# A change to a kernel

A Trainium2 kernel in Tile. Each change is traced through the code before it is run; then its result is given, and at the end why.

## The inputs

From the reference program:

~~~python
D_MODEL = 2048
BATCH = 1
SEQ = 256
DEPTH = 1
N_META = 16
CHUNK = 128
PAD_FRONT = CHUNK - N_META
A_HEADS = D_MODEL // 256
A_QK_DIM = 64
A_V_DIM = 128
D_A = A_HEADS * A_V_DIM
R_HEADS = D_MODEL // 512
R_QK_DIM = 128
R_V_DIM = 256
D_R = R_HEADS * R_V_DIM
D_MIX = D_A + D_R
COL_SIZES = (A_HEADS * 2 * A_QK_DIM, A_HEADS * 2 * A_QK_DIM, D_A,
             R_HEADS * R_QK_DIM, R_HEADS * R_QK_DIM, D_R, D_R)
SPLITS = tuple(int(s) for s in np.cumsum(COL_SIZES)[:-1])
D_IN = int(sum(COL_SIZES))
D_FF = 256 * math.ceil(8 * D_MODEL / 3 / 256)
CONV_W = 3
EPS = 1e-6
NEG_INF = -1e30
kernel_name = "hymba_diffattn_retnet_convffn"
_drawn_inputs = setup_inputs
def setup_inputs(seed: int = 0) -> dict:
    key = jax.random.key(seed)
    ks = jax.random.split(key, 14)
    f32 = jnp.float32
    nrm = lambda k, shape, s: jax.random.normal(k, shape, f32) * s
    return {
        "x": nrm(ks[0], (BATCH, SEQ, D_MODEL), 1.0),
        "meta_tokens": nrm(ks[1], (N_META, D_MODEL), 1.0),
        "attn_norm": 1.0 + nrm(ks[2], (DEPTH, D_MODEL), 0.02),
        "w_in": nrm(ks[3], (DEPTH, D_MODEL, D_IN), D_MODEL ** -0.5),
        "lambda_qk": nrm(ks[4], (DEPTH, 4, A_QK_DIM), 0.1),
        "attn_subln": 1.0 + nrm(ks[5], (DEPTH, A_V_DIM), 0.02),
        "ret_norm": 1.0 + nrm(ks[6], (DEPTH, R_V_DIM), 0.02),
        "w_out": nrm(ks[7], (DEPTH, D_MIX, D_MODEL), D_MIX ** -0.5),
        "ffn_norm": 1.0 + nrm(ks[8], (DEPTH, D_MODEL), 0.02),
        "w_gate": nrm(ks[9], (DEPTH, D_MODEL, D_FF), D_MODEL ** -0.5),
        "w_up": nrm(ks[10], (DEPTH, D_MODEL, D_FF), D_MODEL ** -0.5),
        "conv_w": nrm(ks[11], (DEPTH, CONV_W, D_FF), CONV_W ** -0.5),
        "w_down": nrm(ks[12], (DEPTH, D_FF, D_MODEL), D_FF ** -0.5),
        "final_norm": 1.0 + nrm(ks[13], (D_MODEL,), 0.02),
    }
def setup_inputs(seed=0):
    import zlib
    import numpy as np
    out = dict(_drawn_inputs(seed))
    spreads = {}
    factors = {'lambda_qk': 21.643,
     'attn_subln': 12.785,
     'ret_norm': 19.211,
     'ffn_norm': 4.448,
     'final_norm': 7.68}
    for name, (base, spread) in spreads.items():
        noise = np.random.default_rng([zlib.crc32(name.encode()), seed]).standard_normal(out[name].shape)
        drawn = base * np.exp(spread * noise) if base else spread * noise
        out[name] = __import__('jax').numpy.asarray(drawn.astype(out[name].dtype))
    for name, factor in factors.items():
        out[name] = (out[name] * factor).astype(out[name].dtype)
    return out
~~~

## The kernel

This version passes the check below. Parts that the changes do not touch are left out, as marked.

~~~python
import math
from contextlib import ExitStack, nullcontext
import numpy as np
import concourse.bass as bass
import concourse.tile as tile
from concourse import mybir
from concourse._compat import with_exitstack
F32 = mybir.dt.float32
F32R = mybir.dt.float32r
BF16 = mybir.dt.bfloat16
I32 = mybir.dt.int32
AF = mybir.ActivationFunctionType
ALU = mybir.AluOpType
AX = mybir.AxisListType
PSUM = bass.MemoryType.PSUM
P = 128
D = 2048
KT = D // P
META = 16
SEQ = 256
T = META + SEQ
Q0 = META - 2
NQ = T - Q0
QT = NQ // 3
TW = 288
TV = 288
XO = 32 - META
GO = 30
GW = 544
GL = 288
KB = [(0, Q0 + QT), (Q0 + QT, Q0 + 2 * QT), (Q0 + 2 * QT, T)]
AH = 8
RH = 4
FF = 5632
NF = FF // P
NB = 4
NW = 512
RPAD = (112, 96, 96)
EPS = 1e-6
FMAX = float(np.finfo(np.float32).max)
LAM_INIT = 0.8 - 0.6 * math.exp(-0.3 * 0)
HK = KT // 2
HOLD = 6
NS = 14
KP = 2 * NS
NPL = (NF - KP) // 2
LEAD = [(4, 6), (2, HOLD + 2)]
PARTS = ("d", "u", "c", "t")
ROOMS = (0, 1, "2a", "2b", "3a", "3b")
RSEQ = [("y", 0), ("g", 0), ("y", 1), ("g", 1), ("y", 2), ("y", 3), ("g", 2), ("g", 3)]
def spread(tiles):
    return [(t, i) for t in tiles for i in range(t.shape[1])]
class Halves:
    def __init__(self, tiles, off, width):
        self.at, self.off, self.width = spread(tiles), off, width
    def __getitem__(self, ix):
        t, i = self.at[ix[1]]
        c = ix[2] if len(ix) > 2 else slice(0, self.width)
        return t[ix[0], i, c.start + self.off:c.stop + self.off]
class Rows:
    def __init__(self, tiles):
        self.tiles = tiles
    def __getitem__(self, ix):
        return self.tiles[ix[1]][(ix[0],) + ix[2:]]
class Packed:
    def __init__(self, tiles):
        self.at = spread(tiles)
    def cols(self, k, b, e):
        t, i = self.at[k]
        return t[:, i, b:e]
    def hi(self, k):
        return self.cols(k, GO, GL)
    def lows(self, k):
        return self.cols(k, GO - 2, GO), self.cols(k, GL, GW)
def down_order():
    out = []
    for g in range(2):
        plain = [("w", 2 * g + j, b) for j in range(2) for b in range(NPL)]
        parts = [("s", p, q) for p in range(NS) for q in PARTS]
        lead, tail = LEAD[g]
        mid = plain[lead:len(plain) - tail]
        seq = plain[:lead]
        n = len(mid) // 2
        at = {len(PARTS) * ((i + 1) * NS // (n + 1)): mid[2 * i:2 * i + 2] for i in range(n)}
        for i, part in enumerate(parts):
            seq += at.get(i, []) + [part]
        out.append(seq + plain[len(plain) - tail:])
    return out
@with_exitstack
def trunk_kernel(ctx, tc, a, out):
    nc = tc.nc
    V, S, PE = nc.vector, nc.scalar, nc.tensor
    cp = ctx.enter_context(tc.tile_pool(name="const", bufs=1))
    big = ctx.enter_context(tc.tile_pool(name="big", bufs=1))
    wp = ctx.enter_context(tc.tile_pool(name="wts", bufs=1))
    sp = ctx.enter_context(tc.tile_pool(name="small", bufs=2))
    dp = ctx.enter_context(tc.tile_pool(name="dram", bufs=1, space=bass.MemoryType.DRAM))
    xs = [big.tile([P, HK * n // 2, TW], F32R, tag=f"act{i}", name=f"x{i}")
          for i, n in zip(ROOMS, (2, 2, 1, 1, 1, 1))]
    xhi, xlo = Halves([xs[0], *xs[2:4]], XO, T), Halves([xs[1], *xs[4:]], XO, T)
    chunks = []
    for j in range(4):
        chunks.append(a["w_first"][j])
    for j in range(44):
        chunks.append(a["w_in"][j])
    for j in range(16):
        chunks.append(a["w_out"][j])
    for j in range(NF):
        chunks.append(a["w_gate"][j])
        chunks.append(a["w_up"][j])
    nw = len(chunks)
    keep = tc.keep_in_program_order
    entries = [(c, h) for c in range(len(chunks)) for h in range(2)]
    order = down_order()
    mixed = {}
    for g, seq in enumerate(order):
        ids = {}
        for kind, x, y in seq:
            key = (kind, x, y // 2 if kind == "w" else None)
            if key not in ids:
                ids[key] = len(chunks)
                if kind == "s":
                    mixed[len(chunks)] = len(mixed)
                    chunks.append(a["w_mix"][g, x])
                else:
# ... lines 126 to 135 left out
    def behind():
        while pending:
            pending.pop(0)[1]()
    def load(c):
        turn = (c - nw) % 5 if c >= nw else 0
        if turn == 3:
            t = pools["dn"].tile([P, D], F32, tag="sraw", name=f"raw{c}")
        elif turn == 4:
            t = big.tile([P, D], F32, tag="act1", name=f"raw{c}")
        else:
            t = wp.tile([P, D], F32, tag="raw", bufs=3, name=f"raw{c}")
        if c in mixed:
            g, p = divmod(mixed[c], NS)
            n = mixed[c]
            if not n:
                pools["fa"], pools["fb"] = [big.tile([P, 9 * P], F32R, tag="act2" + i,
# ... lines 152 to 158 left out
            sw = big.tile([P, 2 * NW], F32, tag="act3" + "ab"[n % 2], name=f"sw{g}_{p}")
            w, sd, td = a["w_mix"][g, p], pools["sd"][p], pools["td"][g, p]
            keep(nc.sync.dma_start(out=t[:, :2 * NW], in_=w[:, :2 * NW]))
            keep(nc.sync.dma_start(out=t[:, 2 * NW:], in_=td[:, NW:]))
            behind()
            if n % 3 < 2:
                keep(nc.sync.dma_start(out=f6[:, :6 * P].bitcast(F32), in_=sd))
            else:
                for i in range(2):
                    keep(nc.sync.dma_start(out=sf[i].bitcast(F32),
                                           in_=sd[:, 3 * i * P:3 * (i + 1) * P]))
            pools["sf"][g, p] = sf
            pools["sw"][g, p] = sw
            def fill():
                keep(nc.sync.dma_start(out=sw[:, :NW], in_=w[:, 2 * NW:3 * NW]))
                keep(nc.sync.dma_start(out=sw[:, NW:], in_=td[:, :NW]))
            pending.append((c, fill))
            if not n:
                behind()
        else:
            ins = nc.sync.dma_start(out=t, in_=chunks[c])
            if c >= nw:
                keep(ins)
                behind()
        raw[c] = t
    def prep(hf):
        c, s = entries[hf]
        held = len(entries) - 1 - hf
        if held < 2:
            hi, lo = [big.tile([P, 1024], F32R, tag=f"act{2 + held}{i}", name=f"end{held}{i}")
                      for i in "ab"]
        elif c >= nw and (hf - 2 * nw) % 4 == 3:
            wx = big.tile([P, 2 * 1024], F32R, tag="act0", name=f"wx{hf}")
            hi, lo = wx[:, :1024], wx[:, 1024:]
        else:
            hi = wp.tile([P, 1024], F32R, tag="whi", bufs=3, name=f"whi{hf}")
            lo = wp.tile([P, 1024], F32R, tag="wlo", bufs=3, name=f"wlo{hf}")
        pin = keep if hf >= 2 * nw + 4 else (lambda ins: ins)
        def halves(src, b, e):
            with tc.high_priority() if 8 < hf < 16 else nullcontext():
                pin(S.copy(out=hi[:, b:e], in_=src))
                pin(V.tensor_tensor(out=lo[:, b:e], in0=src, in1=hi[:, b:e].bitcast(F32),
                                    op=ALU.subtract))
        if c in mixed:
            g, p = divmod(mixed[c], NS)
            if s == "d":
                halves(raw[c][:, :2 * NW], 0, 2 * NW)
                pin(V.tensor_tensor(out=raw[c][:, :NW], in0=raw[c][:, :NW],
                                    in1=raw[c][:, 2 * NW:3 * NW], op=ALU.subtract))
            elif s == "u":
                halves(raw[c][:, 2 * NW:], 0, 2 * NW)
            elif s == "c":
                if pending and pending[0][0] == c:
                    behind()
                halves(pools["sw"][g, p], 0, 2 * NW)
            else:
                halves(raw[c][:, :NW], 0, NW)
        else:
            halves(raw[c][:, s * 1024:(s + 1) * 1024], 0, 1024)
        pairs[hf] = (hi, lo)
        if s in (1, PARTS[-1]):
            raw.pop(c)
    def ahead(hf):
        deep = hf >= 2 * nw
        while state["dma"] < len(chunks) and opens[state["dma"]] <= hf + (6 if deep else 4):
            if state["dma"] in mixed and not deep:
                break
            load(state["dma"])
            state["dma"] += 1
        while state["prep"] < len(entries) and state["prep"] <= hf + (3 if deep else 2):
            prep(state["prep"])
            state["prep"] += 1
    def rsqrt(x, shape, pool, tag, o=None, tags=None):
        tags = tags or (tag + "i", tag + "t", tag + "o")
        i = pool.tile(shape, I32, tag=tags[0], name=tag + "i")
        V.tensor_scalar(out=i, in0=x.bitcast(I32), scalar1=1, scalar2=None,
                        op0=ALU.logical_shift_right)
        V.tensor_scalar(out=i, in0=i, scalar1=-1, scalar2=0x5F3759DF,
                        op0=ALU.mult, op1=ALU.add)
        y = i.bitcast(F32)
        t = pool.tile(shape, F32, tag=tags[1], name=tag + "t")
        if o is None:
            o = pool.tile(shape, F32, tag=tags[2], name=tag + "o")
# ... lines 242 to 248 left out
    pp = early.enter_context(tc.tile_pool(name="early", bufs=1))
    epad = pp.tile([P, 48], F32, name="epad")
    V.memset(epad, 0.0)
    ones = pp.tile([P, P], F32, name="ones")
    V.memset(ones, 1.0 / D)
    cpad = cp.tile([P, 160], F32, name="cpad")
    V.memset(cpad, 0.0)
    onesr = pp.tile([P, P], F32R, name="onesr")
    V.memset(onesr.bitcast(F32), 1.0)
    warm = pp.tile([P, 512], BF16, name="warm")
    V.memset(warm, 0.0)
    rstd1 = pp.tile([P, T], F32, name="rstd1")
    rstd2 = cp.tile([P, NQ], F32, name="rstd2")
    ps1 = ctx.enter_context(tc.tile_pool(name="ps1", bufs=1, space=PSUM))
    def misc(name):
        return ps1.tile([P, 512], F32, tag="misc", bufs=3, name=name)
    psx = ps1.tile([P, 2, 512], F32, tag="sc", bufs=1, name="psx")
# ... lines 266 to 268 left out
    junk0 = pp.tile([P, 1], F32, name="junk0")
    V.tensor_copy(out=junk0, in_=wps[:, 0:1])
    first = [ps1.tile([P, 512], F32, tag="mm", bufs=3, name=f"mm{i}") for i in range(3)]
    first.append(misc("mm3"))
    FN = [(Q0, NQ), (0, T), (0, T), (Q0, NQ)]
    with tc.tile_pool(name="start", bufs=2) as st:
        acc = st.tile([P, 4, T], F32, name="acc", bufs=1)
        xrs, rws = [], []
        for c in range(4):
            xr = st.tile([P, 4, T + 1], F32, tag="xr", bufs=4, name=f"xr{c}")
            if c < 3:
                rw = wp.tile([P, D], F32, tag="raw", bufs=3, name=f"raw{c}")
            else:
                rw = big.tile([P, D], F32, tag="htok0", name="raw3")
            cuts = [[(b, b + 1) for b in range(4)], [(0, 1), (1, 2), (2, 4)]][c] if c < 2 else [
                (0, 2), (2, 4)]
            for b, e in cuts:
                lead = c == 0 and b == 0
                (nc.scalar if lead else nc.sync).dma_start(
                    out=xr[:, b:e], in_=a["x"][:, 4 * c + b:4 * c + e])
# ... lines 289 to 293 left out
        for c in range(4):
            xr, rw = xrs[c], rws[c]
            for half in range(2):
                whi = wp.tile([P, 1024], F32R, tag="whi", bufs=3, name=f"whi{2 * c + half}")
                wlo = wp.tile([P, 1024], F32R, tag="wlo", bufs=3, name=f"wlo{2 * c + half}")
                for jj in range(2):
# ... lines 300 to 303 left out
                    V.scalar_tensor_tensor(out=xlo[:, k], in0=xr[:, j, :T], scalar=xg,
                                           in1=xhi[:, k].bitcast(F32),
                                           op0=ALU.mult, op1=ALU.subtract)
                    fine = c == 0 or c == 1 and half == 0
                    if fine or jj == 0:
                        n = 512 if fine else 1024
# ... lines 310 to 324 left out
        for c in range(4):
            if c == 0:
                S.activation(out=acc, in_=xrs[c][:, :, :T], func=AF.Square)
            else:
                sq = st.tile([P, 4, T], F32, tag="sq", name=f"sq{c}")
# ... lines 330 to 333 left out
        with tc.high_priority():
# ... lines 335 to 338 left out
            eps = st.tile([P, 1], F32, name="eps", bufs=1)
            V.memset(eps, EPS)
            ms = st.tile([P, T], F32, name="ms", bufs=1)
            rt = st.tile([P, T], F32, name="r1t", bufs=1)
# ... lines 343 to 350 left out
    def const(name, shape, pool=cp):
        t = pool.tile(shape, F32, name="c_" + name)
        nc.sync.dma_start(out=t, in_=a[name])
        return t
    lq = pp.tile([P, 4, 64], F32, name="lq")
# ... lines 356 to 362 left out
    nlam = cp.tile([P, 1], F32, name="nlam")
    sub8 = cp.tile([P, 1], F32, name="sub8")
    def lam_task():
        lqp = pp.tile([P, 2, 64], F32, name="lqp")
        V.tensor_tensor(out=lqp, in0=lq[:, 0:4:2], in1=lq[:, 1:4:2], op=ALU.mult)
        lam = pp.tile([P, 2], F32, name="lam")
        V.tensor_reduce(out=lam, in_=lqp, axis=AX.X, op=ALU.add)
        S.activation(out=lam, in_=lam, func=AF.Exp)
        V.scalar_tensor_tensor(out=nlam, in0=lam[:, 1:2], scalar=-LAM_INIT, in1=lam[:, 0:1],
                               op0=ALU.add, op1=ALU.subtract)
        V.tensor_scalar(out=sub8, in0=sub, scalar1=1.0 - LAM_INIT, scalar2=None, op0=ALU.mult)
# ... lines 374 to 387 left out
    nop = lambda: None
    def pump(n):
        for _ in range(n):
            if side:
                side.pop(0)()
    def unit(idx):
        if idx < 6:
            return misc(f"mm{idx}")
        if idx == 6:
            return psx[:, 1]
        return ps1.tile([P, 512], F32, tag="mm", bufs=3, name=f"mm{idx}")
    def steps(idx, pumps):
        for half in range(2):
            hf = 2 * idx + half
            ahead(hf)
            whi, wlo = pairs.pop(hf)
            for kk in range(HK):
                yield half * HK + kk, whi[:, kk * P:(kk + 1) * P], wlo[:, kk * P:(kk + 1) * P]
                if kk == HK // 2 - 1 or kk == HK - 1:
                    pump(pumps)
    def gemm(idx, hi, lo, t0, n, pumps):
        if idx < 4:
            return first[idx]
        ps = unit(idx)
        for k, wh, wl in steps(idx, pumps):
            xh = hi[:, k, t0:t0 + n]
            xl = lo[:, k, t0:t0 + n]
            PE.matmul(ps[:, :n], wh, xh, start=(k == 0), stop=False)
            PE.matmul(ps[:, :n], wh, xl, start=False, stop=False)
            PE.matmul(ps[:, :n], wl, xh, start=False, stop=(k == KT - 1))
        return ps
    def gemm_q(idx, src, pumps):
        ps = unit(idx)
        for k, wh, wl in steps(idx, pumps):
            PE.matmul(ps[:, :NQ + 2], wh, src.cols(k, GO - 2, GL), start=(k == 0), stop=False)
            PE.matmul(ps[:, 4:NQ + 2], wh, src.cols(k, GL, GW), start=False, stop=False)
            PE.matmul(ps[:, 2:NQ + 2], wl, src.hi(k), start=False, stop=(k == KT - 1))
        edge = sp.tile([P, 2], F32, tag="edge", name=f"edge{idx}")
        S.copy(out=edge, in_=ps[:, 0:2])
        V.tensor_tensor(out=ps[:, 2:4], in0=ps[:, 2:4], in1=edge, op=ALU.add)
        return ps[:, 2:NQ + 2]
    def gemm_t(idx, src):
        ps = unit(idx)
        for k, wh, wl in steps(idx, 0):
            if k == KT - 1:
                PE.matmul(ps[:, :SEQ], wl, src.cols(k, GO + 2, GL), start=False, stop=False)
            PE.matmul(ps, wh, src.cols(k, GO + 2, GW), start=(k == 0), stop=(k == KT - 1))
            if k < KT - 1:
                PE.matmul(ps[:, :SEQ], wl, src.cols(k, GO + 2, GL), start=False, stop=False)
        return ps
    with ExitStack() as p1:
        yp = p1.enter_context(tc.tile_pool(name="y", bufs=1))
        ap_ = p1.enter_context(tc.tile_pool(name="att", bufs=2))
        ys = Packed([yp.tile([P, KT, GW], F32R, name="ys")])
        def row_rstd(ss, width, name):
            m = sp.tile([QT, 3], F32, tag="ms3", name=name)
            fin = sp.tile([QT, 3], F32, tag="fin3", name=name + "f")
            V.tensor_scalar(out=m, in0=ss, scalar1=1.0 / width, scalar2=EPS,
                            op0=ALU.mult, op1=ALU.add)
            V.tensor_scalar(out=fin, in0=m, scalar1=FMAX, scalar2=None, op0=ALU.is_le)
            V.tensor_scalar(out=m, in0=m, scalar1=FMAX, scalar2=None, op0=ALU.min)
            r = rsqrt(m, [QT, 3], sp, "r3")
            V.tensor_tensor(out=r, in0=r, in1=fin, op=ALU.mult)
            return r
        klz = big.tile([P, 2, 2, T], F32R, tag="htok1", name="klz")
# ... lines 453 to 456 left out
        def turned(v, vb, hv, c):
            V.transpose(out=vb, in_=v)
            for i in range(4):
                d = c * P + i * 32
                nc.sync.dma_start(
                    out=hv[:, d:d + 32].rearrange("(b t) f -> t b f", t=32),
                    in_=vb[i * 32:(i + 1) * 32].rearrange("t (b f) -> t b f", f=32))
        def rows(vt, hv):
            nc.sync.dma_start(out=vt[:RPAD[0], 0], in_=hv[:RPAD[0]])
            one = hv[KB[1][0]:KB[1][0] + RPAD[1]]
            two = bass.AP(tensor=one.tensor, offset=one.offset,
                          ap=[list(one.ap[0]), [QT * one.ap[0][0], 2], list(one.ap[1])])
            nc.sync.dma_start(out=vt[:RPAD[1], 1:3], in_=two)
        def att_tasks(h, qf, kf, q, k, hv):
# ... lines 471 to 473 left out
            vt = ap_.tile([P, 3, P], F32, tag="vt", name=f"vt{h}")
            at = [ap_.tile([P, 3 - j, QT], F32, tag=f"at{j}", name=f"at{h}_{j}")
                  for j in range(3)]
            bias = ap_.tile([QT, 3, T], F32, tag="bias", bufs=1, name=f"bias{h}")
            def parted():
                pin = keep if h < 2 else (lambda ins: ins)
                for m in range(2):
                    hs, os = slice(m * 64, m * 64 + 64), slice(64 - m * 64, 128 - m * 64)
                    S.copy(out=q[hs, m], in_=qf[hs])
                    pin(V.tensor_tensor(out=q[os, m], in0=qf[hs], in1=q[hs, m].bitcast(F32),
                                        op=ALU.subtract))
                    S.copy(out=k[0][hs, m], in_=kf[hs])
                    pin(V.tensor_copy(out=k[0][os, m], in_=kf[hs]))
                    pin(V.tensor_tensor(out=k[1][hs, m], in0=kf[hs],
                                        in1=k[0][hs, m].bitcast(F32), op=ALU.subtract))
            def prelude():
                S.activation(out=bias, in_=base, func=AF.Copy, scale=slope)
            yo = ap_.tile([QT, 3, P], F32, tag="yo", name=f"yo_{h}")
            ss = sp.tile([QT, 3], F32, tag="ss3", name=f"ss{h}")
            def scores(i):
                def f():
                    nk = KB[i][1]
                    ps = ps1.tile([P, 2, 512], F32, tag="sc", bufs=1, name=f"sc{h}_{i}")
# ... lines 497 to 502 left out
                    t = ap_.tile([QT, 2, T], F32, tag="t", name=f"t{h}_{i}")
                    nm = sp.tile([QT, 2], F32, tag="nm", name=f"nm{h}_{i}")
# ... lines 505 to 509 left out
                    e = ap_.tile([QT, 2, T], F32, tag="e", name=f"e{h}_{i}")
                    sm = sp.tile([QT, 2], F32, tag="sm", name=f"sm{h}_{i}")
# ... lines 512 to 519 left out
                    A = ap_.tile([QT, T], F32, tag="A", bufs=3, name=f"A{h}_{i}")
# ... lines 521 to 524 left out
            def vload():
                rows(vt, hv)
            def atr():
                pa = [misc(f"pa{h}_0"), misc(f"pa{h}_1")]
                for j, (b, e) in enumerate(KB):
                    for i in range(j, 3):
                        c = (i - j) * QT + (j == 1) * NQ
                        PE.transpose(pa[j // 2][:e - b, c:c + QT], As[i][:, b:e],
                                     idt[:QT, :QT])
                for j, (b, e) in enumerate(KB):
                    c = (j == 1) * NQ
                    (V.tensor_copy if j else S.copy)(
                        out=at[j][:e - b].rearrange("p a b -> p (a b)"),
                        in_=pa[j // 2][:e - b, c:c + (3 - j) * QT])
            def av():
                ps = misc(f"po{h}")
                for i in range(3):
                    for j in range(i + 1):
# ... lines 543 to 552 left out
            def ytr():
                ps = misc(f"py{h}")
                for i in range(3):
                    PE.transpose(ps[:, i * QT:(i + 1) * QT], yo[:, i], idt[:QT, :QT])
                split(ys, h, ps[:, :NQ], sub8)
            def values():
                av()
                while late:
                    late.pop()()
                late.append(ytr)
            return [parted, prelude, scores(0), scores(1), nop, scores(2), vload, nop, atr,
                    nop, values, nop]
        def ret_tasks(r, k, q, hv):
            dt_ = ap_.tile([P, 2, NQ], F32, tag="t", name=f"dk_{r}")
# ... lines 567 to 569 left out
            sd = [ap_.tile([P, (3 - j) * QT], F32, tag=f"at{j}", name=f"sd{r}_{j}")
                  for j in range(3)]
            vt = ap_.tile([P, 3, 2 * P], F32, tag="q2", name=f"rvt{r}")
            st = {}
            def scores():
                pr = [misc(f"rs{r}_0"), misc(f"rs{r}_1")]
                for j, (b, e) in enumerate(KB):
                    n, d = (3 - j) * QT, (j == 1) * NQ
                    PE.matmul(pr[j // 2][:e - b, d:d + n], k[:, b:e], q[:, j * QT:],
                              start=True, stop=True)
                for j, (b, e) in enumerate(KB):
                    n, d = (3 - j) * QT, (j == 1) * NQ
                    V.tensor_tensor(out=sd[j][:e - b], in0=pr[j // 2][:e - b, d:d + n],
                                    in1=dk[j], op=ALU.mult)
            def vtr():
                rows(vt, hv)
            def av():
                y = st["y"] = ps1.tile([P, 2, 512], F32, tag="sc", bufs=1, name=f"ro{r}")
# ... lines 588 to 593 left out
                for c in range(2):
                    q_ = ap_.tile([P, NQ], F32, tag="A", bufs=3, name=f"rsq{r}_{c}")
# ... lines 596 to 599 left out
            def stats():
                m = ap_.tile([P, NQ], F32, tag="rm", bufs=1, name=f"rm{r}")
                V.tensor_tensor(out=m, in0=st[0], in1=st[1], op=ALU.add)
                mh = ap_.tile([P, NQ], F32R, tag="sl0", name=f"rmh{r}")
                ml = ap_.tile([P, NQ], F32R, tag="at0", name=f"rml{r}")
# ... lines 605 to 612 left out
            def scale():
                for c in range(2):
                    t = ap_.tile([P, NQ], F32, tag="rt", bufs=4, name=f"rt{r}_{c}")
                    V.tensor_tensor(out=t, in0=st["y"][:, c, :NQ], in1=st["r"], op=ALU.mult)
                    yn[r, c] = t
            return [scores, vtr, *[nop] * (7 if r < RH - 1 else 5), av, nop, stats, scale]
        yn = {}
        def gate_task(r, c, g):
            def f():
                kt = AH + 2 * r + c
                t = yn.pop((r, c))
                V.scalar_tensor_tensor(out=t, in0=t, scalar=rn[:, c:c + 1], in1=g,
                                       op0=ALU.mult, op1=ALU.mult)
                split(ys, kt, t)
            return f
# ... lines 628 to 630 left out
        for h in range(AH):
            q = ap_.tile([P, NQ], F32, tag="q", name=f"q{h}")
            k = ap_.tile([P, T], F32, tag="k", name=f"k{h}")
            v = ap_.tile([P, TV], F32, tag="v", name=f"v{h}")
# ... lines 635 to 642 left out
            hv = dp.tile([TV, P], F32, name=f"hv{h}")
            turned(v, ap_.tile([P, TV], F32, tag="g0", name=f"vb{h}"), hv, 0)
            idx += 3
            q2 = ap_.tile([P, 2, NQ], F32R, tag="q2", name=f"q2_{h}")
            k2 = ap_.tile([P, 2, T], F32R, tag="k2", name=f"k2_{h}")
            kl = klz[:, h % 2]
            side.extend(att_tasks(h, q, k, q2, (k2, kl), hv))
        for kind, r in RSEQ:
            if kind == "g":
                for c in range(2):
                    g = ap_.tile([P, TV], F32, tag=f"g{c}", name=f"rg{r}_{c}")[:, :NQ]
# ... lines 654 to 659 left out
            k = ap_.tile([P, T], F32, tag="k", name=f"rk{r}")
            q = ap_.tile([P, NQ], F32, tag="q", name=f"rq{r}")
            ps = gemm(idx, xhi, xlo, 0, T, 1)
            V.tensor_tensor(out=k, in0=ps[:, :T], in1=rk_, op=ALU.mult)
            ps = gemm(idx + 1, xhi, xlo, Q0, NQ, 1)
            V.tensor_tensor(out=q, in0=ps[:, :NQ], in1=rq_, op=ALU.mult)
            vb = ap_.tile([P, 2, TV], F32, tag="k2", name=f"rvb{r}")
            hv = dp.tile([TV, 2 * P], F32, name=f"rhv{r}")
            for c in range(2):
                v = ap_.tile([P, TV], F32, tag="e" if c else "v", name=f"rv{r}_{c}")
                nc.gpsimd.memset(v[:, T:], 0.0)
                ps = gemm(idx + 2 + c, xhi, xlo, 0, T, 1)
                V.tensor_tensor(out=v[:, :T], in0=ps[:, :T], in1=rk_, op=ALU.mult)
                turned(v, vb[:, c], hv, c)
            idx += 4
            side.extend(ret_tasks(r, k, q, hv))
        pump(len(side))
        gs = Packed([big.tile([P, KT * n // 8, GW], F32R, tag=f"act{i}", name=f"g{i}")
                     for i, n in zip(ROOMS, (2, 2, 1, 1, 1, 1))])
        hd = dp.tile([SEQ, D], F32, name="hd")
        acc2 = yp.tile([P, NQ], F32, name="acc2")
        for j in range(KT):
            xr = ap_.tile([P, TV], F32, tag="g0", name=f"xres{j}")[:, :NQ]
            nc.sync.dma_start(out=xr, in_=a["x"][:, j, Q0:T])
            ps = gemm_q(idx + j, ys, 1)
            hT = ap_.tile([P, TV], F32, tag="g1", name=f"hT{j}")[:, :NQ]
            V.tensor_tensor(out=hT, in0=ps[:, :NQ], in1=xr, op=ALU.add)
            if j == 0:
                S.activation(out=acc2, in_=hT, func=AF.Square)
            else:
                sq = ap_.tile([P, NQ], F32, tag="rt", bufs=4, name=f"hsq{j}")
                S.activation(out=sq, in_=hT, func=AF.Square)
                V.tensor_tensor(out=acc2, in0=acc2, in1=sq, op=ALU.add)
            split(gs, j, hT, g2[:, j:j + 1])
            hb = ap_.tile([P, SEQ], F32, tag="t", name=f"hb{j}")
            V.transpose(out=hb, in_=hT[:, 2:])
            for i in range(4):
                c = j * P + i * 32
                nc.sync.dma_start(
                    out=hd[:, c:c + 32].rearrange("(b t) f -> t b f", t=32),
                    in_=hb[i * 32:(i + 1) * 32].rearrange("t (b f) -> t b f", f=32))
        pump(len(side))
        ps = misc("pr2")
        PE.matmul(ps[:, :NQ], ones, acc2, start=True, stop=True)
        m2 = yp.tile([P, NQ], F32, name="m2")
        V.tensor_scalar(out=m2, in0=ps[:, :NQ], scalar1=EPS, scalar2=None, op0=ALU.add)
        rsqrt(m2, [P, NQ], yp, "r2", rstd2)
        idx += KT
    early.close()
    with ExitStack() as p2:
        fp = p2.enter_context(tc.tile_pool(name="ff", bufs=1))
        fhi = fp.tile([P, NF, SEQ], F32R, name="fhi")
        flo = fp.tile([P, NF, SEQ], F32R, name="flo")
        p3 = ExitStack()
        fw = p3.enter_context(tc.tile_pool(name="fw", bufs=2))
        sd = [dp.tile([P, 6 * P], F32, name=f"sd{p}") for p in range(NS)]
        us = {}
        td = {}
        staged = []
        halfs = []
        order_g = [(g, p) for g in range(2) for p in range(NS)]
        def stage():
            n = len(td) + len(staged)
            if n < len(order_g):
                t = big.tile([P, 4, NW], F32, tag=f"htok{n % 2}", name=f"ts{n}")
                g, p = order_g[n]
                keep(nc.gpsimd.dma_start(out=t.rearrange("p a c -> p (a c)"),
                                         in_=a["w_mix"][g, p]))
                staged.append((g, p, t))
        def sums():
            g, p, t = staged.pop(0)
            keep(V.tensor_tensor(out=t[:, 3], in0=t[:, 0], in1=t[:, 3], op=ALU.subtract))
            keep(V.tensor_tensor(out=t[:, 2], in0=t[:, 3], in1=t[:, 2], op=ALU.add))
            keep(V.tensor_tensor(out=t[:, 1], in0=t[:, 1], in1=t[:, 2], op=ALU.subtract))
            o = td[g, p] = dp.tile([P, 3 * NW], F32, name=f"td{g}_{p}")
            keep(nc.gpsimd.dma_start(out=o, in_=t[:, 1:].rearrange("p a c -> p (a c)")))
            stage()
        for f in range(NF):
            if f < 2:
                stage()
            elif staged and f % 4 != 3:
                sums()
            if f in (41, 42):
                m = f - 41
                halfs.append(big.tile([P, D], F32, tag=f"htok{m}", name=f"htok{m}"))
                keep(nc.sync.dma_start(out=halfs[m], in_=hd[m * P:(m + 1) * P]))
            ps = gemm_q(idx, gs, 0)
            g = fw.tile([P, NQ], F32, tag="g", name=f"fg{f}")
            V.tensor_tensor(out=g, in0=ps[:, :NQ], in1=rstd2, op=ALU.mult)
            c = fw.tile([P, SEQ], F32, tag="c", name=f"fc{f}")
            V.tensor_scalar(out=c, in0=g[:, 0:SEQ], scalar1=cw[:, f, 0:1], scalar2=None,
                            op0=ALU.mult)
            for i in (1, 2):
                V.scalar_tensor_tensor(out=c, in0=g[:, i:i + SEQ], scalar=cw[:, f, i:i + 1],
                                       in1=c, op0=ALU.mult, op1=ALU.add)
            s = fw.tile([P, SEQ], F32, tag="s", name=f"fs{f}")
            S.activation(out=s, in_=c, func=AF.Silu)
            V.tensor_tensor(out=s, in0=s, in1=rstd2[:, 2:], op=ALU.mult)
            ps = gemm_t(idx + 1, gs)
            ul = fw.tile([P, SEQ], F32, tag="ul", name=f"ful{f}")
            S.copy(out=ul, in_=ps[:, SEQ:])
            u = ul
            V.tensor_tensor(out=u, in0=ps[:, :SEQ], in1=ul, op=ALU.add)
            V.tensor_tensor(out=u, in0=u, in1=s, op=ALU.mult)
            n = P if f < KP and f % 2 == 0 else SEQ
            S.copy(out=fhi[:, f, :n], in_=u[:, :n])
            V.tensor_tensor(out=flo[:, f, :n], in0=u[:, :n], in1=fhi[:, f, :n].bitcast(F32),
                            op=ALU.subtract)
            if f < KP and f % 2 == 0:
                us[f] = u
            elif f < KP:
                a1, a2 = us.pop(f - 1), u
                p = f // 2
                sm = fw.tile([P, 4, P], F32, tag="sm", bufs=1, name=f"sm{p}")
                V.tensor_tensor(out=sm[:, 0], in0=a1[:, P:], in1=a2[:, P:], op=ALU.add)
                V.tensor_tensor(out=sm[:, 1], in0=sm[:, 0], in1=a1[:, :P], op=ALU.subtract)
                V.tensor_tensor(out=sm[:, 2], in0=a1[:, :P], in1=a1[:, P:], op=ALU.subtract)
                V.tensor_tensor(out=sm[:, 3], in0=a2[:, :P], in1=sm[:, 1], op=ALU.subtract)
                s1 = fhi[:, f - 1, P:]
                S.copy(out=s1, in_=sm[:, 0])
                V.tensor_tensor(out=flo[:, f - 1, P:], in0=sm[:, 0], in1=s1.bitcast(F32),
                                op=ALU.subtract)
                sh = fw.tile([P, 2, 3, P], F32R, tag="sh", bufs=1, name=f"sh{p}")
                S.copy(out=sh[:, 0], in_=sm[:, 1:])
                V.tensor_tensor(out=sh[:, 1], in0=sm[:, 1:], in1=sh[:, 0].bitcast(F32),
                                op=ALU.subtract)
                keep(nc.gpsimd.dma_start(out=sd[p], in_=sh.rearrange("p a b c -> p (a b c)")
                                         .bitcast(F32)))
            idx += 2
        p3.close()
        dn = p2.enter_context(tc.tile_pool(name="dn", bufs=1))
        pools["dn"] = dn
        htok = Rows(halfs)
        pools["sf"], pools["sw"], pools["sd"], pools["td"] = {}, {}, sd, td
        fns = {}
        def norm(g):
            t = dn.tile([P, 2 * NW], F32, tag="fn", name=f"fn{g}")
            nc.gpsimd.dma_start(out=t, in_=a["final_norm"][:, g * 2 * NW:(g + 1) * 2 * NW]
                                .to_broadcast([P, 2 * NW]))
            fns[g] = t
        def norm_scale(g):
            keep(V.tensor_scalar(out=fns[g], in0=fns[g], scalar1=-0.5, scalar2=None,
                                 op0=ALU.mult))
        side.extend([nop] * 24 + [lambda: norm(0)] + [nop] * 12 + [lambda: norm_scale(0)])
        so = sp.tile([P, 2, NB + 1], F32, name="so", bufs=1)
        pre = sp.tile([P, 2], F32, name="pre", bufs=1)
        root = sp.tile([P, 1], F32, name="root", bufs=1)
        HW = NW // 2
        LB = (NB - 1) * NW
        def triple(o, ah, al, wh, wl, start, stop, pin=lambda ins: ins):
            pin(PE.matmul(o, ah, wh, start=start, stop=False))
            PE.matmul(o, ah, wl, start=False, stop=False)
            PE.matmul(o, al, wh, start=False, stop=stop)
        def acts(m, k):
            c = slice(m * P, (m + 1) * P)
            return fhi[:, k, c], flo[:, k, c]
        def forms(p, i):
            return [t[:, i * P:(i + 1) * P] for t in pools["sf"][g, p]]
        def down(o, m, b, hf, c0=0, n=NW, start=False, stop=False, pin=lambda ins: ins):
            whi, wlo = pairs[hf]
            for kk in range(2):
                ws = slice(kk * NW + c0, kk * NW + c0 + n)
                triple(o, *acts(m, KP + 2 * b + kk), whi[:, ws], wlo[:, ws],
                       start and kk == 0, stop and kk == 1, pin)
        def square(m, b, e, slot):
            j = dn.tile([P, NW], F32, tag="t", name=f"sq{m}_{slot}")
            S.activation(out=j[:, :e - b], in_=htok[:, m, b:e], func=AF.Square,
                         accum_out=so[:, m, slot:slot + 1])
        def weigh(m, b, e):
            h = htok[:, m, b:e]
            g = b // (2 * NW)
            ins = V.tensor_tensor(out=h, in0=h, in1=fns[g][:, b - g * 2 * NW:e - g * 2 * NW],
                                  op=ALU.mult)
            if b < LB:
                keep(ins)
        def known(m, n):
            keep(V.tensor_reduce(out=pre[:, m:m + 1], in_=so[:, m, :n], axis=AX.X, op=ALU.add))
            V.tensor_scalar(out=pre[:, m:m + 1], in0=pre[:, m:m + 1],
                            scalar1=1.0 / D, scalar2=EPS, op0=ALU.mult, op1=ALU.add)
        def last(m, slot):
            x = sp.tile([P, 1], F32, tag="fx", name=f"fx{m}")
            r = sp.tile([P, 1], F32, tag="fr", name=f"fr{m}")
            z = sp.tile([P, 1], F32, tag="fz", name=f"fz{m}")
            hh = sp.tile([P, 1], F32, tag="fh", name=f"fh{m}")
            s_ = so[:, m, slot:slot + 1]
            r_ = sp.tile([P, 1], F32, tag="frr", name=f"frr{m}")
            S.activation(out=r_, in_=s_, func=AF.Sqrt, scale=1.0 / D, bias=pre[:, m:m + 1])
            V.scalar_tensor_tensor(out=x, in0=s_, scalar=1.0 / D, in1=pre[:, m:m + 1],
                                   op0=ALU.mult, op1=ALU.add)
            V.reciprocal(out=r, in_=r_)
            V.tensor_scalar(out=hh, in0=r, scalar1=r, scalar2=x, op0=ALU.mult, op1=ALU.mult)
            V.tensor_scalar(out=z, in0=hh, scalar1=-3.0, scalar2=r, op0=ALU.add, op1=ALU.mult)
            return z
        def add(h, x):
            V.tensor_tensor(out=h, in0=x, in1=h, op=ALU.add)
        e = 2 * idx
        for g in range(2):
            bank = {}
            def room(key):
                if key in bank:
                    return bank[key]
                if key in (5, 7):
                    xx = ps1.tile([P, 2, 512], F32, tag="sc", bufs=1, name=f"x{g}_57")
                    bank[5], bank[7] = xx[:, 0], xx[:, 1]
                elif key in ((0, 0), (1, 0), (0, 1)):
                    bank[key] = ps1.tile([P, NW], F32, tag="mm", bufs=3,
                                         name=f"o{g}_{key[0]}{key[1]}")
                else:
                    bank[key] = misc(f"o{g}_11" if key == (1, 1) else f"x{g}_{key}")
                return bank[key]
            res = {(m, j): htok[:, m, (2 * g + j) * NW:(2 * g + j + 1) * NW]
                   for m in range(2) for j in range(2)}
            left = {1: NS, 5: NS, 6: NS, 7: NS}
            for m in range(2):
                for j in range(2):
                    left[m, j] = 2 * NPL + (NS if (m, j) != (1, 1) else 0)
            if g:
                left[1, 1] -= 2 * HOLD
            fresh = set(left)
            def product(key, ac, wt, c0):
                left[key] -= 1
                ws = slice(c0, c0 + NW)
                triple(room(key), *ac, wt[0][:, ws], wt[1][:, ws], key in fresh, left[key] == 0)
                fresh.discard(key)
            def joined(bank=bank, res=res):
                t = dn.tile([P, NW], F32, tag="t", name=f"t{g}")
                def f1():
                    S.copy(out=t, in_=bank[1])
                    add(res[0, 0], bank[1])
                def f2():
                    add(t, bank[6])
                    add(res[0, 1], t)
                def f3():
                    add(res[0, 1], bank[5])
                    add(t, bank[7])
                def f4():
                    add(res[1, 0], t)
                    add(res[1, 1], t)
                def f5():
                    add(res[1, 1], bank[5])
                return [f1, f2, f3, f4, f5]
            def squared(m, n):
                return lambda: square(m, n * NW, (n + 1) * NW, n)
            def weighed(m, n):
                return lambda: weigh(m, n * NW, (n + 1) * NW)
            def take(m, j, bank=bank, res=res, left=left):
                def f():
                    assert not left[m, j]
                    add(res[m, j], bank[m, j])
                return f
            seq = order[g]
            last_s = max(i for i, x in enumerate(seq) if x[0] == "s")
            held = []
            for i, (kind, x, y) in enumerate(seq):
                ahead(e)
                if g and i >= len(seq) - HOLD:
                    held.append((y, e))
                    e += 1
                    pump(1)
                    continue
                wt = pairs[e]
                if kind == "w":
                    for m in range(2):
                        for kk in range(2):
                            product((m, x % 2), acts(m, KP + 2 * y + kk), wt, kk * NW)
                elif y == "d":
                    product((0, 0), acts(0, 2 * x + 1), wt, NW)
                    product((0, 1), forms(x, 2), wt, 0)
                elif y == "u":
                    product(6, forms(x, 0), wt, 0)
                    product(7, forms(x, 1), wt, NW)
                elif y == "c":
                    product(1, acts(0, 2 * x), wt, 0)
                    product((1, 0), acts(1, 2 * x + 1), wt, NW)
                else:
                    product(5, acts(1, 2 * x), wt, 0)
                pairs.pop(e)
                e += 1
                if i == last_s:
                    side.extend([*joined(), take(0, 0), take(1, 0)])
                    if g:
                        for m in range(2):
                            side.extend([squared(m, 2), weighed(m, 2)])
                        side.append(lambda: S.activation(out=root, in_=so[:, 1, 2:3],
                                                         func=AF.Sqrt))
                pump(2 if g and i > last_s else 1)
            if not g:
                side.extend([take(0, 1), take(1, 1)] + [nop] * 6)
                for m, n in ((0, 0), (1, 0), (0, 1), (1, 1)):
                    side.extend([squared(m, n), nop, nop, weighed(m, n), nop])
                side.extend([nop] * 12 + [lambda: norm(1)] + [nop] * 12 + [lambda: norm_scale(1)])
                continue
            pump(len(side))
            po = [bank[0, 1], bank[1, 1]]
            nb = NPL
            h1 = htok[:, 1, LB:]
            keep(V.tensor_tensor(out=h1, in0=po[1], in1=h1, op=ALU.add))
            known(0, NB - 1)
            for b, hf in held:
                down(po[0], 0, b, hf, stop=b == nb - 1)
            h0 = htok[:, 0, LB:]
            V.tensor_tensor(out=h0, in0=po[0], in1=h0, op=ALU.add)
            square(0, LB, D, NB - 1)
            weigh(0, LB, D)
            z = last(0, NB - 1)
            z0 = z
            for c in range(2):
                o = ps1.tile([P, NW], F32, tag="mm", bufs=3, name=f"oe{c}")[:, :HW]
                for i, (b, hf) in enumerate(held):
                    down(o, 1, b, hf, c * HW, HW, start=i == 0, stop=i == HOLD - 1, pin=keep)
                b_, e_ = LB + c * HW, LB + (c + 1) * HW
                hc = htok[:, 1, b_:e_]
                ins = V.tensor_tensor(out=hc, in0=o, in1=hc, op=ALU.add)
                if c:
                    keep(ins)
                square(1, b_, e_, NB - 1 + c)
                weigh(1, b_, e_)
                if c == 0:
                    known(1, NB)
                    for b_, e_, eng in ((0, 640, S), (640, 1344, V), (1344, D, V)):
                        hs = htok[:, 0, b_:e_]
                        if eng is S:
                            S.activation(out=hs, in_=hs, func=AF.Copy, scale=z0)
                        else:
                            V.tensor_scalar(out=hs, in0=hs, scalar1=z0, scalar2=None, op0=ALU.mult)
                    nc.sync.dma_start(out=out[:P, :1024], in_=htok[:, 0, :1024])
                    nc.sync.dma_start(out=out[:P, 1024:], in_=htok[:, 0, 1024:])
            z = last(1, NB)
            for b_, e_, eng in ((0, 256, V), (1280, 1664, S), (256, 768, V), (1664, D, S),
                                (768, 1280, V)):
                hs = htok[:, 1, b_:e_]
                if eng is S:
                    S.activation(out=hs, in_=hs, func=AF.Copy, scale=z)
                else:
                    V.tensor_scalar(out=hs, in0=hs, scalar1=z, scalar2=None, op0=ALU.mult)
                nc.sync.dma_start(out=out[P:, b_:e_], in_=hs)
def _layout(inputs):
    f = lambda n: np.asarray(inputs[n])
    x = np.concatenate([f("meta_tokens"), f("x")[0]], axis=0)
    xg = np.concatenate([x, f("attn_norm")], axis=0)
    d = {"x": xg.T.reshape(KT, P, T + 1).transpose(1, 0, 2)}
    w_in = f("w_in")[0]
    sizes = [1024, 1024, 1024, 512, 512, 1024, 1024]
    off = [sum(sizes[:i]) for i in range(7)]
    cols = []
    for h in range(AH):
        cols += [off[0] + h * P, off[1] + h * P, off[2] + h * P]
    for kind, r in RSEQ:
        if kind == "g":
            cols += [off[6] + r * 2 * P, off[6] + r * 2 * P + P]
        else:
            cols += [off[4] + r * P, off[3] + r * P]
            cols += [off[5] + r * 2 * P, off[5] + r * 2 * P + P]
    w = w_in.reshape(KT, P, 48, P).transpose(2, 1, 0, 3)
    w = w[[c // P for c in cols]]
    d["w_first"] = w[:4].reshape(4, P, 4, 4, P).transpose(2, 1, 3, 0, 4).reshape(4, P, D)
    d["w_in"] = w[4:].reshape(44, P, D)
    d["w_out"] = f("w_out")[0].reshape(KT, P, KT, P).transpose(2, 1, 0, 3).reshape(KT, P, D)
    for n in ("w_gate", "w_up"):
        d[n] = f(n)[0].reshape(KT, P, NF, P).transpose(2, 1, 0, 3).reshape(NF, P, D)
    wd = f("w_down")[0].reshape(NF, P, NB, NW)
    d["w_down"] = wd[KP:].reshape((NF - KP) // 4, 4, P, NB, NW).transpose(3, 0, 2, 1, 4).reshape(
        NB, (NF - KP) // 4, P, 4 * NW)
    d["w_mix"] = np.stack([np.stack([np.concatenate(
        [wd[2 * p + 1, :, 2 * g + 1], wd[2 * p + 1, :, 2 * g], wd[2 * p, :, 2 * g],
         wd[2 * p, :, 2 * g + 1]], axis=1) for p in range(NS)]) for g in range(2)])
    d["ffn_norm"] = f("ffn_norm")[0].reshape(KT, P).T
    d["attn_subln"] = f("attn_subln")[0].reshape(P, 1)
    d["ret_norm"] = f("ret_norm")[0].reshape(2, P).T
    d["lambda_qk"] = f("lambda_qk")[0]
    d["conv_w"] = f("conv_w")[0].reshape(3, NF, P).transpose(2, 1, 0)
    d["final_norm"] = f("final_norm").reshape(1, D)
    d["ident"] = np.eye(P, dtype=np.float32)
    qp = Q0 + np.arange(NQ).reshape(3, QT).T
    dist = (qp[:, :, None] - np.arange(T)[None, None, :]).astype(np.float64)
    d["alibi"] = np.where(dist >= 0, -dist, -1e30 * 2.0 ** AH).astype(np.float32)
    lg = np.log1p(-(2.0 ** (-5.0 - np.arange(RH))))
    dd = ((Q0 + np.arange(NQ))[None, :] - np.arange(T)[:, None]).astype(np.float64)
    dec = np.where(dd[None] >= 0, np.exp(lg[:, None, None] * np.maximum(dd, 0)[None]), 0.0)
    dec = (dec * 128.0 ** -0.5).astype(np.float32)
    rows = lambda w, n, ax: np.pad(w, [(0, n - w.shape[i] if i == ax else 0)
                                       for i in range(w.ndim)])
    d["decay0"] = dec[:, :KB[0][1], :]
    d["decay1"] = np.concatenate([dec[:, KB[1][0]:KB[1][1], QT:], dec[:, KB[2][0]:, 2 * QT:]],
                                 axis=2)
    d["decay0"] = rows(d["decay0"], RPAD[0], 1)
    d["decay1"] = rows(d["decay1"], RPAD[1], 1)
    d["alibi"] = rows(d["alibi"], RPAD[1], 0)
    return {k: np.ascontiguousarray(v) for k, v in d.items()}
def build(arrs):
    import concourse.bacc as _bacc
    import concourse.tile as _tile
    from concourse import mybir as _mybir
    nc = _bacc.Bacc("TRN2", target_bir_lowering=False, num_devices=1)
    arrays, args = {}, {}
    for name, v in arrs.items():
        arrays[f"in_{name}_dram"] = v
        args[name] = nc.dram_tensor(f"in_{name}_dram", v.shape, _mybir.dt.from_np(v.dtype),
                                    kind="ExternalInput").ap()
    o = nc.dram_tensor("out_0_dram", (SEQ, D), _mybir.dt.from_np(np.dtype("float32")),
                       kind="ExternalOutput").ap()
    with _tile.TileContext(nc, schedule_with_timeline_sim=True) as tc:
        trunk_kernel(tc, args, o)
    return nc, arrays
def kernel(**inputs):
    from concourse.bass_utils import run_bass_kernel_spmd as _run
    nc, arrays = build(_layout(inputs))
    r = _run(nc, [arrays], core_ids=[0])
    return np.asarray(r.results[0]["out_0_dram"]).reshape(1, SEQ, D)
~~~

## The check

Each version is built for the chip and then run in the instruction-level simulator with its race detector on. The run must end, and the outputs must be finite and agree with the reference within bounds. A version can fail by a data race, a semaphore race, a deadlock, NaN or inf, wrong values, a read of memory that it has not written, or a refusal by the build. The simulator fills memory that was never written with NaN and refuses most reads of bytes that still belong to an earlier tile. Tile gives a tile its slot at its first write; tiles of one tag take their slots in the order in which the code first writes them, while other ready work may be reordered; a deadlock over slots is found when the kernel is built. The race detector takes semaphore waits and drains, with what follows from them, as order. Queue order serves between TensorE's matmuls and transposes, except in the row-tile case below; on another engine it does not order a compute instruction's write after an earlier compute instruction's read, whatever the distance. It also counts as data races, when nothing orders them, two engines on one PSUM bank and 32-partition quadrant, reads included; two matmuls from different row tiles of one tiling mode into one bank and quadrant; and two Pool instructions in which different Q7 cores both read or both write the same 16 partitions, the cores being counted from each operand's start partition. A wait on an engine's compute instruction covers its earlier compute instructions. Most reads of SBUF or PSUM bytes last written under another tensor's name are refused, padding included.

## Change 1, to the kernel above

~~~diff
--- before.py
+++ after.py
@@ -41,10 +41,10 @@
 LAM_INIT = 0.8 - 0.6 * math.exp(-0.3 * 0)
 HK = KT // 2
 HOLD = 6
-NS = 14
+NS = 16
 KP = 2 * NS
 NPL = (NF - KP) // 2
-LEAD = [(4, 6), (2, HOLD + 2)]
+LEAD = [(4, 4), (2, HOLD + 2)]
 PARTS = ("d", "u", "c", "t")
 ROOMS = (0, 1, "2a", "2b", "3a", "3b")
 RSEQ = [("y", 0), ("g", 0), ("y", 1), ("g", 1), ("y", 2), ("y", 3), ("g", 2), ("g", 3)]
@@ -737,7 +737,7 @@
         for f in range(NF):
             if f < 2:
                 stage()
-            elif staged and f % 4 != 3:
+            elif staged and f % 8 != 7:
                 sums()
             if f in (41, 42):
                 m = f - 41
@@ -851,7 +851,7 @@
             V.tensor_scalar(out=z, in0=hh, scalar1=-3.0, scalar2=r, op0=ALU.add, op1=ALU.mult)
             return z
         def add(h, x):
-            V.tensor_tensor(out=h, in0=x, in1=h, op=ALU.add)
+            keep(V.tensor_tensor(out=h, in0=x, in1=h, op=ALU.add))
         e = 2 * idx
         for g in range(2):
             bank = {}
@@ -915,7 +915,6 @@
                 if g and i >= len(seq) - HOLD:
                     held.append((y, e))
                     e += 1
-                    pump(1)
                     continue
                 wt = pairs[e]
                 if kind == "w":
@@ -942,7 +941,7 @@
                             side.extend([squared(m, 2), weighed(m, 2)])
                         side.append(lambda: S.activation(out=root, in_=so[:, 1, 2:3],
                                                          func=AF.Sqrt))
-                pump(2 if g and i > last_s else 1)
+                pump(1)
             if not g:
                 side.extend([take(0, 1), take(1, 1)] + [nop] * 6)
                 for m, n in ((0, 0), (1, 0), (0, 1), (1, 1)):
@@ -950,15 +949,16 @@
                 side.extend([nop] * 12 + [lambda: norm(1)] + [nop] * 12 + [lambda: norm_scale(1)])
                 continue
             pump(len(side))
-            po = [bank[0, 1], bank[1, 1]]
+            po = bank[0, 1]
             nb = NPL
             h1 = htok[:, 1, LB:]
-            keep(V.tensor_tensor(out=h1, in0=po[1], in1=h1, op=ALU.add))
+            if NPL > HOLD:
+                keep(V.tensor_tensor(out=h1, in0=bank[1, 1], in1=h1, op=ALU.add))
             known(0, NB - 1)
             for b, hf in held:
-                down(po[0], 0, b, hf, stop=b == nb - 1)
+                down(po, 0, b, hf, stop=b == nb - 1)
             h0 = htok[:, 0, LB:]
-            V.tensor_tensor(out=h0, in0=po[0], in1=h0, op=ALU.add)
+            V.tensor_tensor(out=h0, in0=po, in1=h0, op=ALU.add)
             square(0, LB, D, NB - 1)
             weigh(0, LB, D)
             z = last(0, NB - 1)
~~~

### Trace

**Step 1. The hunks, in order.**
- `NS = 16` gives `KP = 32` and `NPL = (44 - 32)//2 = 6`. `w_mix`, `sd`, `td`, `order_g`, `left` and the reshape of `w_down` follow it. `LEAD[0]` goes from (4, 6) to (4, 4), so the plain tail of g=0 shrinks.
- `f % 8 != 7` changes how often `sums()` runs, on tags `htok0` and `htok1`.
- `add` is now wrapped in `keep`. It covers the VectorE evacuations of banks 1, 5, 6, 7 and (m, j) into `htok` and `t`.
- The `pump(1)` in the held branch is gone, and `pump(2 ...)` becomes `pump(1)`. Both change when side tasks are emitted.
- `po` is now `bank[0, 1]` alone, and the read of `bank[1, 1]` is under `if NPL > HOLD`.

**Step 2. down_order.** `plain` holds 12 entries.
- g=0: lead 4, mid `plain[4:8]`, n = 2, keys 4·(16//3) = 20 and 4·(32//3) = 40. All four mid entries are placed, two at a time. The sequence has 4 + 64 + 4 + 4 = 76 entries.
- g=1: lead 2, tail 8, mid `plain[2:4]`, key 32, again 76 entries.

Every b pair (0,1), (2,3), (4,5) stays adjacent. `w_down` reshapes to 12//4 = 3 chunks of 4 rows, and y//2 takes 0 to 2. The layout closes.

**Step 3. Staging.** Do 32 sums fit before f = 41, when `halfs` takes `htok0`? From f = 2 to f = 37 there are 36 values. Those with f % 8 == 7 are 7, 15, 23 and 31, which leaves 32 calls. The last falls at f = 37 and then `staged` is empty. The condition `n < len(order_g)` ends the staging. This fits.

**Step 4. g=1 and bank (1,1).** Held entries are the last six, j=1 with b = 0..5. `left[1,1] = 12 - 12 = 0` and no `product((1, 1), ...)` runs, so the key never enters `bank`. Its read is guarded by `6 > 6`, which is false. The residual rows still get all of b = 0..5 in the two `oe` tiles, and the strassen-like sums through f4 and f5. `bank[0, 1]` is opened by the "d" parts, and `down` stops at b = 5 = nb - 1. The arithmetic closes.

**Step 5. take asserts in g=1.** `left[0,0] = 12 + 16 = 28`. Plain b = 4, 5 come right after the last part. The pumps at last_s and the two after it run f1, f2 and f3. The takes come in `pump(len(side))`, with `left` at zero. The assert holds.

**Step 6. Side queue in g=0.** It starts with 24 + 1 + 12 + 1 = 38 tasks. One leaves per entry, so it is empty after i = 37. last_s is 4 + 64 + 4 - 1 = 71. There `[*joined(), take(0, 0), take(1, 0)]` is appended. Entry 71 emits f1, and 72, 73, 74, 75 emit f2, f3, f4, f5. The entries end with both takes still queued. With the earlier tail of 6 the seven pumps emitted f1 to f5 and both takes exactly. Then `[take(0, 1), take(1, 1)]` and the nops are appended behind them.

**Step 7. First entries of g=1.** Let E = 2·idx + 76 with idx = nw = 4 + 44 + 16 + 88 = 152, so (E - 2·nw) % 4 = 0.
- i = 0: `ahead(E)` emits prep(E+3). Then products go to room (0,0) and room (1,0), both reading pair E. These are new tiles `o1_00` and `o1_10` on tag `mm`, bufs=3. Then the pump emits take(0,0) of g=0.
- i = 1: `ahead(E+1)` emits prep(E+4). The products follow, then the pump emits take(1,0) of g=0.
- i = 2: take(0,1) comes after prep(E+5).

**Step 8. Who holds the mm slots?** g=0 keys (0,0), (1,0) and (0,1) hold all three. Each is released only after its last reader, which is its `take`. take(0,0) frees one slot and `o1_00` takes it. `o1_10` needs another, and that comes only from take(1,0) or take(0,1).

Could the scheduler move those adds forward, since PE matmuls that lack a slot do not block VectorE? In the old form of `add`, nothing pinned them. Now each add is kept, and so are prep's instructions (`pin = keep if hf >= 2 * nw + 4`). The VectorE add of take(1,0) therefore stays behind the kept VectorE subtract of prep(E+4), and take(0,1) behind that.

**Step 9. What does prep(E+4) wait for?** E+4 has residue 0, so it uses `whi` and `wlo`, bufs=3. The `whi` users in order are E, E+1, E+2, then E+4, because E+3 has residue 3 and uses `act0`. So E+4 takes the slot of pair E. That slot is free only after every matmul reading pair E, including those of `product((1, 0), ...)` into `o1_10`.

The circle is:
- matmul on pair E into `o1_10` needs an mm slot;
- the slot needs take(1,0) or take(0,1);
- those adds are kept behind the subtract of prep(E+4);
- that subtract writes `wlo`, whose slot needs the matmul on pair E.

**Step 10. Is there a way out?** take(0,0) is free: it sits behind prep(E+3), which needs only pair E-1, whose matmuls write g=0 banks. But it yields one slot, already used by `o1_00`. `room` sends (1,0) to `mm`, not to `misc`. Parts of `prep` and `load` are left out, but the tile tags and `pin` are printed. The circle stays closed.

**Step 11. Remaining places.** `known(0, NB - 1)` reads slots 0 to 2 of `so`, and squared(m, 2) is emitted by `pump(len(side))` before it. Removing the held pump only delays these. No fault appears there.

**Step 12. Weighing.** Only one fault was found, and it does not depend on timing: two slot waits and one program-order edge close a cycle at the start of g=1. The forecast is that the build will report a deadlock over slots before any value is computed.

Verdict before the run: it deadlocks (chance of passing: 6 in 100).

### Result

The version deadlocked.

~~~text
DeadlockException: Deadlock detected!
Tile fn1_13026 (needed by I-13027, InstDMACopy from kernel.py::797) is waiting for a slot of tag 'fn' of pool 'dn' (bufs=1); all of that tag's slots are held by fn0_11882.
Tile sw1_2_12565 (needed by I-12613, InstDMACopy from kernel.py::173) is waiting for a slot of tag 'act3a' of pool 'big' (bufs=1); all of that tag's slots are held by sw1_0_12420.
Tile whi384_12521 (needed by I-12523, InstTensorCopy from kernel.py::199) is waiting for a slot of tag 'whi' of pool 'wts' (bufs=3); all of that tag's slots are held by whi380_12441, whi381_12459, whi382_12477.
Tile o1_10_12513 (needed by I-12514, InstMatmult from kernel.py::810) is waiting for a slot of tag 'mm' of pool 'ps1' (bufs=3); all of that tag's slots are held by o0_01_11645, o0_10_11578, o1_00_12506.
If the tiles on a line above must be live at the same time, raise bufs= for their tag or give some of them another tag.
  line 1066, in kernel: nc, arrays = build(_layout(inputs))
  line 1061, in build: with _tile.TileContext(nc, schedule_with_timeline_sim=True) as tc:
~~~

## Trying a fix

Steps 6 to 10 found it: `whi384` is pair E+4, `whi380` is pair E, and `o1_10` waits while `o0_10` and `o0_01` await their takes. The repair must emit both queued takes within g=0, keeping the shorter tail and kept adds; the `sw1_2` and `fn1` lines follow from the stall.

~~~diff
--- before.py
+++ after.py
@@ -942,5 +942,5 @@
                         side.append(lambda: S.activation(out=root, in_=so[:, 1, 2:3],
                                                          func=AF.Sqrt))
-                pump(1)
+                pump(2 if not g and i > last_s else 1)
             if not g:
                 side.extend([take(0, 1), take(1, 1)] + [nop] * 6)
~~~

Entry 71 emits one task and entries 72 to 75 up to eight, so all seven leave before pair E+3 is prepared. Both `mm` slots for `o1_00` and `o1_10` then come free without pair E, and take(0,1) follows at i = 0, before its bank is needed at i = 2. The g=1 pumping is unchanged. The remaining risk is a second fault among the left-out loads or at the end of g=1, hidden so far by the deadlock. Chance of passing: 83 in 100.

The patched version passed the check.

The run confirms that emitting both takes inside g=0 cures the fault; no second fault showed in the check, and the patched version was not run on a chip. By the printed pumps all seven tasks have left by entry 74. The kept adds, the shorter tail and the single pump of g=1 stay; only the one-task spacing after `last_s` in g=0 goes. Emitting both takes within g=0 is more than the circle demands. By the printed order, one extra pump there would emit take(0,0), and take(1,0) would follow at i = 0, still ahead of prep(E+4); that form was not run.

## Why change 1 failed

The rule comes from the stated check: a tile takes its slot at its first write, and the build stops on a circle of slot waits, to which program order kept by `keep` adds edges. Before the change two things protected these lines: the tail of six let both takes leave within g=0, and `add` was not kept, so no pinned prep could hold back an evacuation.

On a chip. The build stops while the instructions are being ordered, so no program exists and nothing reaches a chip.

The trace in hindsight. The forecast was right, and by the real cause. Steps 6 to 10 decided it, and apart from one remark in step 10 they hold: the two takes left queued, three `mm` slots, the kept adds, and the slot of pair E. Step 9 follows the circle through `wlo`; the message shows it through `whi`, whose copy feeds the same kept subtract. That remark in step 10 is false where it says that parts of `prep` are left out: `prep` is printed whole, and the lines left out nearby are in `load` and just before `behind`. The step's conclusion rests on printed tags and `pin`, and the result settles that no free slot broke the circle. The patched version moves only the pumps of g=0 and passes, which bears out step 6.

To carry over. When queued bank evacuations are kept in program order with pinned weight preps, count the pumps that run before those preps, and check that the evacuation which frees the slot of a new bank is emitted before any such prep whose own slot waits on a matmul into that bank.
